# A change to a kernel

A Trainium2 kernel in raw Bass. Each change is traced through the code before it is run; then its result is given, and at the end why.

## The inputs

From the reference program:

~~~python
D_MODEL = 1024
BATCH = 1
SEQ = 128
DEPTH = 2
DEC_BATCH = 1
DEC_SEQ = 128
PAST_LEN = 128
GRID_W = 64
HEAD_DIM = 64
W_GROUP = D_MODEL // 4
H_GDN = W_GROUP // HEAD_DIM
H_RET = W_GROUP // HEAD_DIM
H_NAT = W_GROUP // HEAD_DIM
SC_WIDTH = W_GROUP
GDN_CONV = 3
SC_CONV = 3
CHUNK = 64
WIN_ROWS = 8
WIN_COLS = 16
QBLOCK = 128
ROPE_BASE = 10000.0
N_GROUPS = 4
EXPERTS_PER_GROUP = 8
N_EXPERTS = N_GROUPS * EXPERTS_PER_GROUP
TOP_K = 2
EXPERT_FF = 256
EPS = 1e-6
IN_SIZES = (3 * W_GROUP, W_GROUP, 2 * H_GDN, 2 * H_GDN, 3 * W_GROUP, W_GROUP, 3 * W_GROUP, 3 * SC_WIDTH)
IN_WIDTH = 3 * W_GROUP + W_GROUP + 4 * H_GDN + 4 * W_GROUP + 3 * W_GROUP + 3 * SC_WIDTH
kernel_name = 'hybrid_diffusion_parallel_heads_step'
~~~

The reference program's inputs, by name, type and shape:

~~~text
x_prompt: float32 [1, 128, 1024]
x_sample: float32 [1, 128, 1024]
state_gdn: float32 [1, 2, 2, 4, 64, 64]
state_ret: float32 [1, 2, 2, 4, 64, 64]
cache_nat_k: float32 [1, 2, 128, 4, 64]
cache_nat_v: float32 [1, 2, 128, 4, 64]
c: float32 [1, 1024]
c_ctx: float32 [1024]
ada_w: float32 [2, 1024, 6144]
ada_b: float32 [2, 6144]
norm_mix_w: float32 [2, 1024]
norm_ffn_w: float32 [2, 1024]
w_in: float32 [2, 1024, 3600]
gdn_conv_w: float32 [2, 3, 768]
gdn_a_log: float32 [2, 2, 4]
gdn_dt_bias: float32 [2, 2, 4]
gdn_norm_w: float32 [2, 64]
ret_gamma_logit: float32 [2, 2, 4]
nat_q_norm_w: float32 [2, 64]
nat_k_norm_w: float32 [2, 64]
nat_rpb: float32 [2, 4, 15, 31]
sc_conv_w: float32 [2, 3, 256]
w_out: float32 [2, 1024, 1024]
router_group_w: float32 [2, 1024, 4]
router_group_b: float32 [2, 4]
router_expert_w: float32 [2, 1024, 32]
router_expert_b: float32 [2, 32]
moe_w_gate: float32 [2, 32, 1024, 256]
moe_w_up: float32 [2, 32, 1024, 256]
moe_w_down: float32 [2, 32, 256, 1024]
~~~

## The kernel

This version passes the check below. Parts that the changes do not touch are left out, as marked.

~~~python
import math
from contextlib import ExitStack
import numpy as np
import concourse.bass as bass
from concourse import mybir
F32 = mybir.dt.float32
I32 = mybir.dt.int32
F32R = mybir.dt.float32r
ACT = mybir.ActivationFunctionType
ALU = mybir.AluOpType
AX = mybir.AxisListType
P = 128
D_MODEL, DEPTH = 1024, 2
KT = D_MODEL // P
NS = 2
TOK = NS * P
HEADS, HD = 4, 64
GRID_W, WIN_ROWS, WIN_COLS = 64, 8, 16
N_GROUPS, PER_GROUP, FF = 4, 8, 256
N_EXPERTS = N_GROUPS * PER_GROUP
ROUTER = N_GROUPS + N_EXPERTS
EPS = 1e-6
BIG = 1e30
QK_SCALE = HD ** -0.5
LEVELS = 7
RING, SLOT = 4, 6144
ADA_SLOTS, IN_SLOTS, OUT_SLOTS = 8, 5, 3
HEAD_SLOTS = ADA_SLOTS + IN_SLOTS + OUT_SLOTS
ADA_TILES = 6
ADA_FIRST = 3
ADA_UNITS = ADA_TILES * KT
def ada_piece(s, level):
    own = ADA_FIRST + (2 if s == 0 else 4)
    if level < 0:
        return own, 0, 2 * ADA_UNITS // 3
    if level == 0:
        return own, 2 * ADA_UNITS // 3, ADA_UNITS // 3
    if s == 0:
        return ADA_FIRST + 3, (level - 1) * (ADA_UNITS // 6), ADA_UNITS // 6
    return None, 0, 0
def ada_load(i):
    return i if i < ADA_FIRST else i + IN_SLOTS
def in_load(i):
    return ADA_FIRST + i
def out_load(i):
    return ADA_SLOTS + IN_SLOTS + i
TOKCOLS = 16 + 2 * HEADS * HD
OUT_TILES = (4, 2, 2)
assert HEAD_SLOTS % RING == 0 and N_EXPERTS % RING == 0
def layout(*parts):
    at, out = 0, {}
    for name, width in parts:
        out[name] = slice(at, at + width)
        at += width
    return out, at
CONST, CONST_W = layout(
# ... lines 57 to 60 left out
PARAM, PARAM_W = layout(
# ... lines 62 to 65 left out
ARENA, ARENA_W = layout(
# ... lines 67 to 69 left out
GROUP_W = 8 * 512
PER = dict(
    ada_mm=8, ada_row=8, ada_tr=8, ada_dve=8, norm_sq=4, norm_mm=2, norm_rs=2, h_scaled=4, h_act=2, h_dve=2,
    proj_mm=15, proj_act=10, proj_dve=5, conv_dve=1, silu_act=1, sc_dve=1,
    sp_in=1, sp_act=1, gates_dve=1,
# ... lines 75 to 88 left out
    ht_hi=4, ht_lo=4, sel=1, ga_mm=8, ga_hi=8, ga_lo=8, cg_mm=1, cg_dve=1, st_mm=2, st_act=2,
# ... lines 90 to 92 left out
def build_trunk(nc, src, dst):
    with ExitStack() as ctx:
        def sb(name, *shape):
            return ctx.enter_context(nc.sbuf_tensor(name, list(shape), F32))
        def two_types(name, *shape):
            with nc.sbuf_tensor(name, list(shape), F32) as plain:
                pass
            rounded = ctx.enter_context(nc.sbuf_tensor(name + "_r", list(shape), F32R))
            return plain, rounded
        ring, ring_r = zip(*(two_types(f"ring{j}", P, SLOT) for j in range(RING)))
        xT = sb("xT", P, KT, TOK)
        hT, hT_r = two_types("hT", P, KT, TOK)
        const = sb("const", P, CONST_W)
        param, param_r = two_types("param", P, PARAM_W)
        arena, arena_r = two_types("arena", P, ARENA_W)
        condT = sb("condT", P, KT, NS)
        condp = sb("condp", P, KT, 2 * (ADA_TILES - 1) + 32)
        adaT = sb("adaT", P, 48, NS)
        scale1 = sb("scale1", P, 2, KT, NS)
        rstd = sb("rstd", P, TOK)
        adarow = rstd[:, 0:P]
        spx = sb("spx", P, 28)
        beta = sb("beta", P, 2, 8)
        nega = sb("nega", P, 8)
        gdec = sb("gdec", P, 2, 8)
# ... lines 118 to 124 left out
        state_flat = state[:].rearrange("p d j n -> p (d j n)")
        rt = state_flat[:, 0:2 * ROUTER].rearrange("p (s n) -> p s n", s=2)
        rs_ = state_flat[:, 2 * ROUTER:2 * ROUTER + 120]
        gin = state_flat[:, 0:32].rearrange("p (s n) -> p s n", s=2)
        comb = sb("comb", P, 2, N_EXPERTS)
        comb_flat = comb[:].rearrange("p s n -> p (s n)")
        spa, spe = comb_flat[:, 0:28], comb_flat[:, 28:56]
        most = ctx.enter_context(nc.sbuf_tensor("most", [P, 1], I32))
        ps = ctx.enter_context(nc.psum_tensor("ps", [P, 8, 512], F32))
        sem = {name: ctx.enter_context(nc.semaphore(name)) for name in PER}
        slot_in = [ctx.enter_context(nc.semaphore(f"slot_in{j}")) for j in range(RING)]
        const_in = ctx.enter_context(nc.semaphore("const_in"))
        cond_in = ctx.enter_context(nc.semaphore("cond_in"))
        cond_zero = ctx.enter_context(nc.semaphore("cond_zero"))
        cond_e = ctx.enter_context(nc.semaphore("cond_silu"))
        state_out = ctx.enter_context(nc.semaphore("state_out"))
        kv_out = ctx.enter_context(nc.semaphore("kv_out"))
        y_out = ctx.enter_context(nc.semaphore("y_out"))
        chain_dve = ctx.enter_context(nc.semaphore("chain_dve"))
        chain_act = ctx.enter_context(nc.semaphore("chain_act"))
        def C(name):
            return const[:, CONST[name]]
        def Q(name):
            return param[:, PARAM[name]]
        def A(name):
            return arena[:, ARENA[name]]
        def bc(ap, *shape):
            return ap.broadcast_to([P, *shape])
# ... lines 153 to 163 left out
        norm = A("norm")
# ... lines 165 to 169 left out
        def group(g, part):
            at = g0 + g * GROUP_W + part * 512
            return arena[:, at:at + 512].rearrange("p (h c) -> p h c", h=HEADS)
# ... lines 173 to 189 left out
        def three(ap):
            return ap.rearrange("p (k c) -> p k c", k=KT)
        def halves(ap):
            return ap.rearrange("p (b n) -> p b n", b=2)
# ... lines 194 to 201 left out
        ht_hi = param_r[:, PARAM["ck"].start:PARAM["ck"].start + 2048].rearrange("p (s n) -> p s n", s=2)
        ht_lo = h_lo.rearrange("p k t -> p (k t)").rearrange("p (s n) -> p s n", s=2)
        norm2 = arena[:, 0:2048]
# ... lines 205 to 213 left out
        after = [C("after_f"), C("after_b")]
# ... lines 215 to 218 left out
        def bank(b, width=512):
            return ps[:, b, 0:width]
        def heads(ap):
            return ap.rearrange("p (h c) -> p h c", h=HEADS)
        def unit_slot(v):
            return 1 + v // 3, slice(v % 3 * 2 * P, (v % 3 + 1) * 2 * P)
        def tiles768(ap, cols):
            return ap.rearrange("p (k n) -> p k n", k=KT)[:, :, cols]
        def proj_bank(u):
            return (u + 2) % 8
        block = ctx.enter_context(nc.Block())
        def rise(layer, name, n):
            return layer * PER[name] + n
        class Links:
            def __init__(self):
                self.count = 0
            def next(self):
                self.count += 1
                return self.count
            def restart(self):
                self.count = 0
        @block.sync
        def _(sp):
            sp.dma_start(condT[:], src["condT"]).then_inc(cond_in, 16)
            def ring_in(n, what):
                rows, width = what
                sp.dma_start(ring[n % RING][:, 0:width], rows).then_inc(slot_in[n % RING], 16)
            loads = [None] * HEAD_SLOTS
            for i in range(ADA_SLOTS):
                loads[ada_load(i)] = ("ada_w", i, SLOT, "ada_mm", i + 1)
            for i in range(IN_SLOTS):
                loads[in_load(i)] = ("w_feat", i - 1, SLOT, "proj_mm", 3 * i + 3)
            loads[in_load(0)] = ("w_tok", None, KT * TOKCOLS, "proj_mm", 3)
            for i in range(OUT_SLOTS):
                loads[out_load(i)] = ("w_out", sum(OUT_TILES[:i]) * KT * P, OUT_TILES[i] * KT * P, "out_mm", i + 1)
            def head_slot(l, i):
                name, part, width, _, _ = loads[i]
                if name == "w_tok":
                    return src[name][l], width
                if name == "w_out":
                    return src[name][l][:, part:part + width], width
                return src[name][l, part], width
            def slot_free(l, i):
                if i < HEAD_SLOTS:
                    _, _, _, name, n = loads[i]
                    sp.wait_ge(sem[name], rise(l, name, n))
                else:
                    sp.wait_ge(sem["down_mm"], rise(l, "down_mm", i - HEAD_SLOTS + 1))
            for l in range(DEPTH):
                for i in range(HEAD_SLOTS):
                    if i >= RING:
                        slot_free(l, i - RING)
                    elif l > 0:
                        slot_free(l - 1, HEAD_SLOTS + N_EXPERTS + i - RING)
                    ring_in(i, head_slot(l, i))
                    if l == 0 and i == 1:
                        sp.dma_start(const[:], src["const"]).then_inc(const_in, 16)
                    if l == 0 and i == 2:
                        sp.dma_start(xT[:], src["xT"]).then_inc(const_in, 16)
                    if i == RING - 1:
                        if l > 0:
                            sp.wait_ge(sem["layer_done"], l + 1)
                        sp.dma_start(param[:], src["param"][l]).then_inc(sem["param_dma"], 16)
                for e in range(RING):
                    slot_free(l, HEAD_SLOTS - RING + e)
                    ring_in(e, (src["moe"][l, e], SLOT))
                with sp.Fori(1, N_EXPERTS // RING) as turn:
                    e4 = turn * RING
                    for j in range(RING):
                        sp.wait_ge(sem["down_mm"], e4 + (l * PER["down_mm"] + j - RING + 1))
                        rows = src["moe"][l, bass.ds(e4 + j, 1)].rearrange("o p n -> (o p) n")
                        ring_in(j, (rows, SLOT))
            sp.wait_ge(sem["layer_done"], DEPTH + 1)
            sp.dma_start(dst["yT"], xT[:]).then_inc(y_out, 16)
            sp.wait_ge(y_out, 16)
        @block.tensor
        def _(pe):
            mm = nc.tensor.matmul
            def in_slot(l, i):
                pe.wait_ge(slot_in[i % RING], l * (16 * (HEAD_SLOTS + N_EXPERTS) // RING) + 16 * (i // RING + 1))
            with pe.Fori(0, DEPTH) as l:
                pe.wait_ge(cond_e, 1)
                pe.wait_ge(sem["layer_done"], rise(l, "layer_done", 1))
                def ada(i, bank_in, units=range(ADA_UNITS)):
                    if units[0] == 0:
                        in_slot(l, ada_load(i))
                    slot = ring[ada_load(i) % RING][:]
                    for u in units:
                        m, k = divmod(u, KT)
                        lead = 2 * (ADA_TILES - 1 - m)
                        j = 32 * (k % 4)
                        last = mm(ps[j:j + 32, bank_in, 0:P], condp[:, k, lead:lead + 32], slot[:, k * 768 + m * P:k * 768 + (m + 1) * P],
                                  start=u < 4, stop=u >= ADA_UNITS - 4, tile_position=(0, j), skip_group_check=True)
                    if units[-1] == ADA_UNITS - 1:
                        last.then_inc(sem["ada_mm"], 1)
                def ada_transpose(i, bank_out):
                    pe.wait_ge(const_in, 32)
                    pe.wait_ge(sem["ada_row"], rise(l, "ada_row", i + 1))
                    mm(ps[:, bank_out, 0:2 * ADA_TILES], adarow, C("fold"),
                       start=True, stop=True).then_inc(sem["ada_tr"], 1)
                for i in range(ADA_FIRST):
                    if i >= 2:
                        pe.wait_ge(sem["ada_row"], rise(l, "ada_row", i - 1))
                    ada(i, 6 + i % 2)
                    if i > 0:
                        if i > 1:
                            pe.wait_ge(sem["ada_dve"], rise(l, "ada_dve", i - 1))
                        ada_transpose(i - 1, 5)
                pe.wait_ge(sem["ada_dve"], rise(l, "ada_dve", ADA_FIRST - 1))
                ada_transpose(ADA_FIRST - 1, 5)
                def norm_sum(squares, part, bank_in, tiles):
                    pe.wait_ge(sem["norm_sq"], rise(l, "norm_sq", part))
                    for k in tiles:
                        last = mm(bank(bank_in, TOK), C("ones"), squares[:, k * TOK:(k + 1) * TOK], start=k == 0, stop=k == KT - 1)
                    if tiles[-1] == KT - 1:
                        last.then_inc(sem["norm_mm"], 1)
                norm_sum(norm, 1, 1, range(KT))
                pe.wait_ge(sem["h_act"], rise(l, "h_act", 1))
                pe.wait_ge(sem["h_dve"], rise(l, "h_dve", 1))
                slot = ring[in_load(0) % RING][:]
# ... lines 339 to 390 left out
                pe.wait_ge(sem["ada_dve"], rise(l, "ada_dve", ADA_FIRST + 1))
# ... lines 392 to 420 left out
                pe.wait_ge(sem["ada_dve"], rise(l, "ada_dve", ADA_FIRST + 2))
# ... lines 422 to 446 left out
                        pe.wait_ge(sem["ada_dve"], rise(l, "ada_dve", ADA_FIRST + 4))
# ... lines 448 to 534 left out
                            pe.wait_ge(sem["ada_dve"], rise(l, "ada_dve", i))
# ... lines 536 to 544 left out
                    pe.wait_ge(sem["ada_dve"], rise(l, "ada_dve", ADA_FIRST + 4 + s))
# ... lines 546 to 600 left out
                mm(ps[:, 1, 8:12], C("ones"), oh4[:, 1], start=False, stop=True).then_inc(sem["rank_mm"], 1)
                pe.wait_ge(const_in, 32)
                pe.wait_ge(sem["flag"], rise(l, "flag", 1))
                def split_products(out, slot_lo, at, x_hi, x_lo, start, stop):
                    hi, lo = w_hi[:, at:at + P], slot_lo[:, at:at + P]
                    mm(out, hi, x_hi, start=start, stop=False, skip_group_check=True)
                    mm(out, hi, x_lo, start=False, stop=False, skip_group_check=True)
                    return mm(out, lo, x_hi, start=False, stop=stop, skip_group_check=True)
                def first_products(e, j, which, name):
                    slot_lo = ring_r[j][:]
                    for fblk in range(2):
                        for k in range(KT):
                            last = split_products(ps[:, 4 + 2 * (j % 2) + which, fblk * TOK:(fblk + 1) * TOK], slot_lo,
                                                  which * 2048 + k * FF + fblk * P, h_hi[:, k, :], h_lo[:, k, :],
                                                  k == 0, k == KT - 1)
                    last.then_inc(sem[name], 1)
                def down(e, j, final):
                    slot_lo = ring_r[j][:]
                    for f8 in range(KT):
                        for kk in range(2):
                            last = split_products(ps[:, f8 // 2, (f8 % 2) * TOK:(f8 % 2 + 1) * TOK], slot_lo,
                                                  4096 + kk * D_MODEL + f8 * P, gated_hi[:, j % 2, kk, :], sg_lo[:, j % 2, kk, :],
                                                  False, final and f8 % 2 == 1 and kk == 1)
                    last.then_inc(sem["down_mm"], 1)
# ... lines 625 to 639 left out
                def gate_up(e, j, group, first_half):
                    hi = w_hi[:, 0:4096].rearrange("p (w k n) -> p k w n", w=2, k=KT)
                    lo = ring_r[j][:, 0:4096].rearrange("p (w k n) -> p k w n", w=2, k=KT)
                    out = bank((j % 2)).rearrange("p (w n) -> p w n", w=2)
                    for k in range(0, 4) if first_half else range(4, KT):
                        x_hi, x_lo = hg_hi[:, k, group:group + P], hg_lo[:, k, group:group + P]
                        mm(out, x_hi, hi[:, k], start=k == 0, stop=False)
                        mm(out, x_lo, hi[:, k], start=False, stop=False)
                        last = mm(out, x_hi, lo[:, k], start=False, stop=k == KT - 1)
                    last.then_inc(sem["half_mm" if first_half else "gu_mm"], 1)
# ... lines 650 to 678 left out
                    pe.wait_ge(sem["ht_hi"], rise(l, "ht_hi", 4))
# ... lines 680 to 710 left out
                        pe.sem_inc(sem[name], n)
                with pe.Else():
                    pe.wait_ge(sem["route_dve"], rise(l, "route_dve", 1))
                    for q in range(N_EXPERTS // 2):
                        b = q % 4
                        if q >= 4:
                            name = "cb_dve" if q % 2 else "cb_act"
# ... lines 718 to 740 left out
        def _(act):
            go = nc.scalar.activation
            act.wait_ge(cond_in, 16)
            act.wait_ge(cond_zero, 1)
            go(condp[:, :, 2 * (ADA_TILES - 1):2 * ADA_TILES], condT[:], ACT.Silu).then_inc(cond_e, 1)
            act.wait_ge(const_in, 32)
            with act.Fori(0, DEPTH) as l:
                links = Links()
                def norm_stats(n):
                    if n == 1:
                        act.wait_ge(sem["layer_done"], rise(l, "layer_done", 1))
                        go(norm, xT[:].rearrange("p k t -> p (k t)"), ACT.Square).then_inc(sem["norm_sq"], 1)
                    else:
                        at = 0
                        for i, tiles in enumerate(OUT_TILES):
                            act.wait_ge(sem["res_dve"], rise(l, "res_dve", i + 1))
                            go(norm2[:, at * TOK:(at + tiles) * TOK], xT[:, at:at + tiles, :].rearrange("p k t -> p (k t)"),
                               ACT.Square).then_inc(sem["norm_sq"], 1)
                            at += tiles
                    act.wait_ge(sem["norm_mm"], rise(l, "norm_mm", n))
                    go(rstd[:], bank(1 if n == 1 else 5, TOK), ACT.Ln, bias=EPS, scale=1.0 / D_MODEL).then_inc(chain_act, 1)
                    act.wait_ge(chain_act, links.next())
                    go(rstd[:], rstd[:], ACT.Exp, scale=-0.5).then_inc(sem["norm_rs"], 1)
                    act.wait_ge(sem["h_scaled"], rise(l, "h_scaled", 2 * n - 1))
                    which, sh = (0, 0) if n == 1 else (1, 24)
                    for k in range(4):
                        for s in range(NS):
                            t = hT[:, k, s * P:(s + 1) * P]
                            last = go(t, t, ACT.Identity, bias=adaT[:, sh + k, s:s + 1], scale=scale1[:, which, k, s:s + 1])
                    last.then_inc(sem["h_act"], 1)
                def ada_rows(i, bank_in):
                    act.wait_ge(sem["ada_mm"], rise(l, "ada_mm", i + 1))
                    if i > 0:
                        act.wait_ge(sem["ada_tr"], rise(l, "ada_tr", i))
                    go(adarow, ps[:, bank_in, 0:P], ACT.Copy).then_inc(sem["ada_row"], 1)
                for i in range(ADA_FIRST):
                    ada_rows(i, 6 + i % 2)
                norm_stats(1)
                act.wait_ge(sem["h_dve"], rise(l, "h_dve", 1))
                act.wait_ge(sem["h_act"], rise(l, "h_act", 1))
                go(ph_hi, hT[:], ACT.Copy).then_inc(sem["h_hi"], 1)
                def unit_high(v):
                    i, cols = unit_slot(v)
                    if v % 3 == 0:
                        n = in_load(i)
                        act.wait_ge(slot_in[n % RING], l * (16 * (HEAD_SLOTS + N_EXPERTS) // RING) + 16 * (n // RING + 1))
                    if v > 1:
                        act.wait_ge(sem["proj_mm"], rise(l, "proj_mm", v + 2))
                    go(pw_hi[v % 2], tiles768(ring[in_load(i) % RING][:], cols), ACT.Copy).then_inc(sem["p_hi"], 1)
                def copy_unit(u, out, how=ACT.Copy):
                    act.wait_ge(sem["proj_mm"], rise(l, "proj_mm", u + 1))
                    go(out, bank(proj_bank(u)), how).then_inc(sem["proj_act"], 1)
                unit_high(0)
                unit_high(1)
                act.wait_ge(sem["sp_in"], rise(l, "sp_in", 1))
                go(spe, spa, ACT.Exp, scale=-1.0).then_inc(chain_act, 1)
                act.wait_ge(chain_act, links.next())
                go(spe, spe, ACT.Ln, bias=1.0).then_inc(chain_act, 1)
                act.wait_ge(chain_act, links.next())
                go(beta[:], gin[:, :, 8:16], ACT.Exp, scale=-1.0).then_inc(chain_act, 1)
# ... lines 801 to 871 left out
                for s in range(NS):
# ... lines 873 to 886 left out
                    for b in range(1, LEVELS):
                        for g in range(2):
                            act.wait_ge(sem["inv_dmm"], rise(l, "inv_dmm", (s * LEVELS + b) * 2 + g + 1))
                            go(group(g, 5).rearrange("p h c -> p (h c)"), bank(2 + g), ACT.Copy).then_inc(sem["inv_dev"], 1)
                        if s == 0 and b == LEVELS - 1:
                            ada_rows(ADA_FIRST + 3, 6)
                act.wait_ge(sem["go_dve"], rise(l, "go_dve", 2))
                go(group(0, 3).rearrange("p h c -> p (h c)"), og.rearrange("p j s c -> p (j s c)"), ACT.Square).then_inc(sem["gn_sq"], 1)
                act.wait_ge(sem["gn_mm"], rise(l, "gn_mm", 1))
                t = group(0, 4).rearrange("p h c -> p (h c)")
                go(t, bank(7), ACT.Ln, bias=EPS, scale=1.0 / HD).then_inc(chain_act, 1)
                act.wait_ge(chain_act, links.next())
                go(t, t, ACT.Exp, scale=-0.5).then_inc(sem["gn_rs"], 1)
                def high(e, j, part, name, freed=None):
                    if part == 0:
                        act.wait_ge(slot_in[j], (l * ((HEAD_SLOTS + N_EXPERTS) // RING) + HEAD_SLOTS // RING + 1) * 16 + (e - j) * (16 // RING))
                    if freed:
                        act.wait_ge(sem[freed], rise(l, freed, e))
                    at = part * 2048
                    go(w_hi[:, at:at + 2048], ring[j][:, at:at + 2048], ACT.Copy).then_inc(sem[name], 1)
                act.wait_ge(sem["gn_out"], rise(l, "gn_out", 1))
                high(0, 0, 0, "hi_gate")
                high(0, 0, 1, "hi_up")
                norm_stats(2)
                act.wait_ge(sem["route_d1"], rise(l, "route_d1", 1))
                go(rs_[:, 0:8], rs_[:, 0:8], ACT.Exp).then_inc(sem["route_exp1"], 1)
                act.wait_ge(sem["route_d2"], rise(l, "route_d2", 1))
# ... lines 914 to 916 left out
                def step(e, j, first=1, ahead=2):
                    if ahead > 0:
                        act.wait_ge(sem["gate_mm"], rise(l, "gate_mm", e + 2))
                        if first > 0:
                            act.wait_ge(sem["down_mm"], rise(l, "down_mm", e))
                        go(sg[:, (j + 1) % 2].rearrange("p f t -> p (f t)"), bank(4 + 2 * ((j + 1) % 2)), ACT.Silu).then_inc(sem["silu"], 1)
                    if ahead > 1:
                        high(e + 2, (j + 2) % RING, 0, "hi_gate", "gate_mm")
                        high(e + 2, (j + 2) % RING, 1, "hi_up", "up_mm")
                    if ahead > 0:
                        act.wait_ge(sem["act_dve"], rise(l, "act_dve", e + 2))
                        go(gated_hi[:, (j + 1) % 2].rearrange("p f t -> p (f t)"), sg[:, (j + 1) % 2].rearrange("p f t -> p (f t)"),
                           ACT.Copy).then_inc(sem["act_hi"], 1)
                        high(e + 1, (j + 1) % RING, 2, "hi_down", "down_mm" if first >= 0 else None)
                def high_half(e, j, name, freed, part):
                    if part == 0:
                        act.wait_ge(slot_in[j], (l * ((HEAD_SLOTS + N_EXPERTS) // RING) + HEAD_SLOTS // RING + 1) * 16 + (e - j) * (16 // RING))
                    act.wait_ge(sem[freed], rise(l, freed, e))
                    cols = slice(part * 1024, part * 1024 + 1024)
                    go(w_hi[:, 0:4096].rearrange("p (w n) -> p w n", w=2)[:, :, cols],
                       ring[j][:, 0:4096].rearrange("p (w n) -> p w n", w=2)[:, :, cols], ACT.Copy).then_inc(sem[name], 1)
                def gathered_step(e, i, turn, ahead=2):
                    if ahead > 1:
                        high_half(e + 2, (i + 2) % RING, "hi_a", "half_mm", 0)
                    if ahead > 0:
                        act.wait_ge(sem["gu_mm"], rise(l, "gu_mm", e + 2))
                        go(g_silu[:, (i + 1) % 2], bank((i + 1) % 2, FF), ACT.Silu).then_inc(sem["g_silu"], 1)
                    if ahead > 1:
                        high_half(e + 2, (i + 2) % RING, "hi_b", "gu_mm", 1)
                    if i == PER_GROUP - 1:
                        act.wait_ge(sem["down_mm"], rise(l, "down_mm", e + 1))
                        go(hg_hi[:, :, bass.ds(turn * P, P)], ps[:, 4:6, :].rearrange("p b (k c) -> p (b k) c", c=P), ACT.Copy).then_inc(sem["yg_hi"], 1)
                for n in range(4):
                    act.wait_ge(sem["ht_mm"], rise(l, "ht_mm", n + 1))
                    go(ht_hi[:, n // 2, (n % 2) * 512:(n % 2 + 1) * 512], bank(2 + n), ACT.Copy).then_inc(sem["ht_hi"], 1)
# ... lines 952 to 987 left out
        def _(dve):
            V = nc.vector
            tt, ts, stt, copy = V.tensor_tensor, V.tensor_scalar, V.scalar_tensor_tensor, V.tensor_copy
            V.memset(natm[:], 0.0).then_inc(sem["layer_done"], 1)
            dve.wait_ge(const_in, 32)
            with dve.Fori(0, DEPTH) as l:
                links = Links()
                dve.wait_ge(sem["layer_done"], rise(l, "layer_done", 1))
                dve.wait_ge(sem["param_dma"], rise(l, "param_dma", 16))
                tt(Q("nat_bias").rearrange("p (a c) -> p a c", c=GRID_W), Q("nat_bias").rearrange("p (a c) -> p a c", c=GRID_W),
                          bc(C("colmask").unsqueeze(1), 2 * HEADS, GRID_W), ALU.add).then_inc(chain_dve, 1)
                dve.wait_ge(chain_dve, links.next())
                def ada_columns(i, bank_out):
                    dve.wait_ge(sem["ada_tr"], rise(l, "ada_tr", i + 1))
                    m = slice(ADA_TILES * i, ADA_TILES * (i + 1))
                    tt(adaT[:, m, :], ps[:, bank_out, 0:2 * ADA_TILES].rearrange("p (m s) -> p m s", s=NS),
                       bc(Q("ada_b")[:, m].unsqueeze(2), ADA_TILES, NS), ALU.add).then_inc(sem["ada_dve"], 1)
                def norm_scale(n, at, name):
                    stt(scale1[:, n], adaT[:, at:at + KT, :], 1.0, bc(Q(name).unsqueeze(2), KT, NS), ALU.add, ALU.mult).then_inc(chain_dve, 1)
                    dve.wait_ge(chain_dve, links.next())
                for i in range(ADA_FIRST):
                    ada_columns(i, 5)
                dve.wait_ge(sem["ada_dve"], rise(l, "ada_dve", ADA_FIRST))
                norm_scale(0, 8, "norm_mix")
                def modulate(n):
                    dve.wait_ge(sem["norm_rs"], rise(l, "norm_rs", n))
                    for half in range(2):
                        k4 = slice(4 * half, 4 * half + 4)
                        tt(hT[:, k4, :], xT[:, k4, :], bc(rstd[:].unsqueeze(1), 4, TOK), ALU.mult).then_inc(sem["h_scaled"], 1)
                    dve.wait_ge(sem["h_scaled"], rise(l, "h_scaled", 2 * n))
                    which, sh = (0, 0) if n == 1 else (1, 24)
                    for k in range(4, KT):
                        for s in range(NS):
                            t = hT[:, k, s * P:(s + 1) * P]
                            last = ts(t, t, scale1[:, which, k, s:s + 1], adaT[:, sh + k, s:s + 1], ALU.mult, ALU.add)
                    last.then_inc(sem["h_dve"], 1)
# ... lines 1024 to 1035 left out
                gam = param[:, PARAM["gamma_cols"].start:PARAM["gamma_rows"].stop]
                ts(spx[:, 16:28], gam, -1.0, None, ALU.mult).then_inc(chain_dve, 1)
                dve.wait_ge(chain_dve, links.next())
                stt(spa, spx[:], -1.0, spx[:], ALU.mult, ALU.max).then_inc(sem["sp_in"], 1)
                dve.wait_ge(sem["h_hi"], rise(l, "h_hi", 1))
                tt(h_lo, hT[:], ph_hi, ALU.subtract).then_inc(sem["h_lo"], 1)
                def unit_low(v):
                    dve.wait_ge(sem["p_hi"], rise(l, "p_hi", v + 1))
                    i, cols = unit_slot(v)
                    tt(tiles768(ring_r[in_load(i) % RING][:], cols), tiles768(ring[in_load(i) % RING][:], cols), pw_hi[v % 2],
                       ALU.subtract).then_inc(sem["p_lo"], 1)
                def conv_tap(tap, out, inp, taps, tiles):
                    for m in range(tiles):
                        k = taps[:, 3 * m + tap:3 * m + tap + 1]
                        t = inp[:, m, :, tap:tap + P]
                        o = out(m)
                        last = ts(o, t, k, None, ALU.mult) if tap == 0 else stt(o, t, k, o, ALU.mult, ALU.add)
                    return last
# ... lines 1054 to 1063 left out
                conv_tap(2, *gdn_taps).then_inc(sem["conv_dve"], 1)
                unit_low(6)
                dve.wait_ge(sem["sp_act"], rise(l, "sp_act", 1))
                stt(spx[:], spx[:], 0.0, spe, ALU.max, ALU.add).then_inc(chain_dve, 1)
                dve.wait_ge(chain_dve, links.next())
                stt(gdec[:], spx[:, 0:16].rearrange("p (s n) -> p s n", s=2), -1.0, bc(nega[:].unsqueeze(1), 2, 8), ALU.mult, ALU.mult)
                tt(gneg[:], spx[:, 0:16].rearrange("p (s n) -> p s n", s=2), bc(nega[:].unsqueeze(1), 2, 8), ALU.mult)
                ts(lg[:], spx[:, 16:28], -1.0, None, ALU.mult)
                ts(beta[:], beta[:], 1.0, None, ALU.add).then_inc(chain_dve, 1)
                dve.wait_ge(chain_dve, links.next())
                V.reciprocal(beta[:], beta[:]).then_inc(chain_dve, 1)
# ... lines 1075 to 1080 left out
                dve.wait_ge(sem["proj_mm"], rise(l, "proj_mm", 13))
                copy(A("sb"), bank(proj_bank(12))).then_inc(sem["proj_dve"], 1)
                dve.wait_ge(sem["silu_act"], rise(l, "silu_act", 1))
                dve.wait_ge(sem["proj_mm"], rise(l, "proj_mm", 14))
                tt(norm[:, 0:1024], A("qkv")[:, 0:1024], A("qkv")[:, 0:1024], ALU.mult)
                dve.wait_ge(sem["proj_act"], rise(l, "proj_act", 5))
                tt(norm[:, 1024:2048], A("natqk"), A("natqk"), ALU.mult).then_inc(sem["qk_sq"], 1)
                dve.wait_ge(sem["proj_mm"], rise(l, "proj_mm", 15))
                dve.wait_ge(sem["proj_act"], rise(l, "proj_act", 10))
# ... lines 1090 to 1092 left out
                for tap in range(3):
                    conv_tap(tap, lambda m: hT[:, 6 + m, :].rearrange("p (s t) -> p s t", s=2), ub, Q("conv_sc"), 2).then_inc(chain_dve, 1)
                    dve.wait_ge(chain_dve, links.next())
                mix_sc = hT[:, 6:8, :].rearrange("p m t -> p (m t)")
                tt(mix_sc, mix_sc, A("sb"), ALU.mult).then_inc(sem["sc_dve"], 1)
# ... lines 1098 to 1152 left out
                def states(out, first):
                    for i in range(2):
                        lo = slice(64 * i, 64 * i + 64)
                        last = copy(out[lo], ps[lo, first:first + 2, :].rearrange("p d (j n) -> p d j n", j=2)[:, :, :, 192 * i:192 * i + HD])
                    return last
# ... lines 1158 to 1243 left out
                gn = group(0, 3).rearrange("p h c -> p (h c)")
                stt(gn, og.rearrange("p j s c -> p (j s c)"), Q("gdn_norm"), group(0, 4).rearrange("p h c -> p (h c)"), ALU.mult, ALU.mult).then_inc(chain_dve, 1)
                dve.wait_ge(chain_dve, links.next())
                tt(hT[:, 0:2, :].rearrange("p m t -> p (m t)"), gn, zg, ALU.mult).then_inc(sem["gn_out"], 1)
                def residual(gate, tiles):
                    for f in tiles:
                        for s in range(NS):
                            t = xT[:, f, s * P:(s + 1) * P]
                            last = stt(t, ps[:, f // 2, (f % 2) * TOK + s * P:(f % 2) * TOK + (s + 1) * P],
                                       adaT[:, gate + f, s:s + 1], t, ALU.mult, ALU.add)
                    return last
                def low(e, j, part, name, made):
                    dve.wait_ge(sem[made], rise(l, made, e + 1))
                    at = part * 2048
                    tt(ring_r[j][:, at:at + 2048], ring[j][:, at:at + 2048], w_hi[:, at:at + 2048], ALU.subtract).then_inc(sem[name], 1)
                low(0, 0, 0, "lo_gate", "hi_gate")
                low(0, 0, 1, "lo_up", "hi_up")
                for i, tiles in enumerate(OUT_TILES):
                    dve.wait_ge(sem["out_mm"], rise(l, "out_mm", i + 1))
                    residual(16, range(sum(OUT_TILES[:i]), sum(OUT_TILES[:i]) + tiles)).then_inc(sem["res_dve"], 1)
                dve.wait_ge(sem["ada_dve"], rise(l, "ada_dve", ADA_SLOTS))
                norm_scale(1, 32, "norm_ffn")
                dve.wait_ge(sem["res_dve"], rise(l, "res_dve", OUT_SLOTS))
                modulate(2)
                dve.wait_ge(sem["route_mm"], rise(l, "route_mm", 1))
# ... lines 1269 to 1272 left out
                dve.wait_ge(state_out, l * 32 + 32)
                tt(rt, ps[:, 0, 0:128].rearrange("p (s n) -> p s n", s=2)[:, :, 0:ROUTER], bc(Q("router_b").unsqueeze(1), 2, ROUTER), ALU.add).then_inc(chain_dve, 1)
                dve.wait_ge(chain_dve, links.next())
                V.tensor_reduce(gm, rt[:, :, 0:4], AX.X, ALU.max).then_inc(chain_dve, 1)
                dve.wait_ge(chain_dve, links.next())
                tt(gd, rt[:, :, 0:4], bc(gm.unsqueeze(2), 2, 4), ALU.subtract).then_inc(chain_dve, 1)
                dve.wait_ge(chain_dve, links.next())
                stt(tmp4, gd, 0.0, bc(prio4.unsqueeze(1), 2, 4), ALU.is_ge, ALU.mult).then_inc(sem["route_d1"], 1)
                dve.wait_ge(sem["route_d1"], rise(l, "route_d1", 1))
                V.tensor_reduce(pick, tmp4, AX.X, ALU.max).then_inc(chain_dve, 1)
                dve.wait_ge(chain_dve, links.next())
                tt(oh4, tmp4, bc(pick.unsqueeze(2), 2, 4), ALU.is_equal).then_inc(sem["route_oh"], 1)
# ... lines 1285 to 1288 left out
                dve.wait_ge(chain_dve, links.next())
                V.tensor_reduce(els, by_group.rearrange("p s g n -> p s n g"), AX.X, ALU.add).then_inc(chain_dve, 1)
                dve.wait_ge(chain_dve, links.next())
                for n, (m, oh) in enumerate(((m1, oh1), (m2, oh2))):
# ... lines 1293 to 1355 left out
                def low_half(e, j, name, made, part):
                    dve.wait_ge(sem[made], rise(l, made, e))
                    cols = slice(part * 1024, part * 1024 + 1024)
                    raw_w, low_w, high_w = (a.rearrange("p (w n) -> p w n", w=2)[:, :, cols]
                                            for a in (ring[j][:, 0:4096], ring_r[j][:, 0:4096], w_hi[:, 0:4096]))
                    tt(low_w, raw_w, high_w, ALU.subtract).then_inc(sem[name], 1)
# ... lines 1362 to 1387 left out
                        dve.wait_ge(sem["ht_hi"], rise(l, "ht_hi", n + 1))
# ... lines 1389 to 1411 left out
                    last.then_inc(sem["layer_done"], 1)
# ... lines 1413 to 1429 left out
                    residual(40, range(KT)).then_inc(sem["layer_done"], 1)
# ... lines 1431 to 1433 left out
        def _(pool):
            G = nc.gpsimd
# ... lines 1436 to 1438 left out
                pool.wait_ge(sem["layer_done"], rise(l, "layer_done", 1))
# ... lines 1440 to 1499 left out
def constants():
# ... lines 1501 to 1503 left out
    def put(name, a):
        c[:, CONST[name]] = a
# ... lines 1506 to 1513 left out
    half = HD // 4
# ... lines 1515 to 1527 left out
    put("colmask", np.tile(np.where(inside, 0.0, -BIG), (P // GRID_W, 1)))
# ... lines 1529 to 1538 left out
def kernel(x_prompt, x_sample, state_gdn, state_ret, cache_nat_k, cache_nat_v, c, c_ctx,
# ... lines 1540 to 1545 left out
    A = np.asarray
    def feat(a):
        a = A(a)
        return np.swapaxes(a.reshape(*a.shape[:-1], -1, P), -1, -2)
    def rows(a):
        a = A(a)
        return np.moveaxis(a.reshape(*a.shape[:-2], -1, P, a.shape[-1]), -3, -2)
    x = np.stack([A(x_prompt)[0], A(x_sample)[0]])
    xT = np.ascontiguousarray(x.reshape(NS, P, KT, P).transpose(3, 2, 0, 1)).reshape(P, KT, TOK)
    condT = np.ascontiguousarray(feat(np.stack([A(c_ctx), A(c)[0]])).transpose(1, 2, 0))
# ... lines 1556 to 1558 left out
    at = np.concatenate([[0], np.cumsum(sizes)])
# ... lines 1560 to 1572 left out
    def put(name, a):
        par[:, :, PARAM[name]] = a
    def everywhere(a):
        return np.broadcast_to(A(a).reshape(DEPTH, 1, -1), (DEPTH, P, A(a)[0].size))
    def pair(a):
        return np.concatenate([A(a), A(a)], 1)[:, :, None]
# ... lines 1579 to 1616 left out
    src = {n: nc.dram_tensor(f"in_{n}", list(a.shape), F32, kind="ExternalInput").ap() for n, a in arrays.items()}
    outs = dict(yT=(P, KT, TOK), nkT=(DEPTH, P, 2, P), nv=(DEPTH, P, 2, 2, HD), s_ret=(DEPTH, P, 4 * HD), s_gdn=(DEPTH, P, 4 * HD))
    dst = {n: nc.dram_tensor(f"out_{n}", list(shape), F32, kind="ExternalOutput").ap() for n, shape in outs.items()}
# ... lines 1620 to 1622 left out
    def state(a):
        return np.asarray(a).reshape(DEPTH, 2, HD, 2, 2, HD).transpose(0, 3, 4, 1, 2, 5).reshape(1, DEPTH, 2, HEADS, HD, HD)
# ... lines 1625 to 1629 left out
~~~

## The check

Each version is built for the chip and then run in the instruction-level simulator with its race detector on. The run must end, and the outputs must be finite and agree with the reference within bounds. A version can fail by a data race, a semaphore race, a deadlock, NaN or inf, wrong values, a read of memory that it has not written, or a refusal by the build. The simulator fills memory that was never written with NaN and refuses most reads of bytes that still belong to an earlier tile. The race detector takes semaphore waits and drains, with what follows from them, as order. Queue order serves between TensorE's matmuls and transposes, except in the row-tile case below; on another engine it does not order a compute instruction's write after an earlier compute instruction's read, whatever the distance. It also counts as data races, when nothing orders them, two engines on one PSUM bank and 32-partition quadrant, reads included; two matmuls from different row tiles of one tiling mode into one bank and quadrant; and two Pool instructions in which different Q7 cores both read or both write the same 16 partitions, the cores being counted from each operand's start partition. A wait on an engine's compute instruction covers its earlier compute instructions. Most reads of SBUF or PSUM bytes last written under another tensor's name are refused, padding included.

## Change 1, to the kernel above

~~~diff
--- before.py
+++ after.py
@@ -105,13 +105,12 @@
         const = sb("const", P, CONST_W)
         param, param_r = two_types("param", P, PARAM_W)
         arena, arena_r = two_types("arena", P, ARENA_W)
-        condT = sb("condT", P, KT, NS)
         condp = sb("condp", P, KT, 2 * (ADA_TILES - 1) + 32)
         adaT = sb("adaT", P, 48, NS)
         scale1 = sb("scale1", P, 2, KT, NS)
         rstd = sb("rstd", P, TOK)
-        adarow = rstd[:, 0:P]
-        spx = sb("spx", P, 28)
+        condT = rstd[:, 0:KT * NS].rearrange("p (k s) -> p k s", k=KT)
+        adarow = sb("adarow", P, P)
         beta = sb("beta", P, 2, 8)
         nega = sb("nega", P, 8)
         gdec = sb("gdec", P, 2, 8)
@@ -125,6 +124,7 @@
         state_flat = state[:].rearrange("p d j n -> p (d j n)")
         rt = state_flat[:, 0:2 * ROUTER].rearrange("p (s n) -> p s n", s=2)
         rs_ = state_flat[:, 2 * ROUTER:2 * ROUTER + 120]
+        spx = state_flat[:, 32:60]
         gin = state_flat[:, 0:32].rearrange("p (s n) -> p s n", s=2)
         comb = sb("comb", P, 2, N_EXPERTS)
         comb_flat = comb[:].rearrange("p s n -> p (s n)")
@@ -239,7 +239,7 @@
                 self.count = 0
         @block.sync
         def _(sp):
-            sp.dma_start(condT[:], src["condT"]).then_inc(cond_in, 16)
+            sp.dma_start(condT, src["condT"]).then_inc(cond_in, 16)
             def ring_in(n, what):
                 rows, width = what
                 sp.dma_start(ring[n % RING][:, 0:width], rows).then_inc(slot_in[n % RING], 16)
@@ -271,10 +271,9 @@
                     elif l > 0:
                         slot_free(l - 1, HEAD_SLOTS + N_EXPERTS + i - RING)
                     ring_in(i, head_slot(l, i))
-                    if l == 0 and i == 1:
+                    if l == 0 and i == 0:
+                        sp.dma_start(xT[:], src["xT"]).then_inc(const_in, 16)
                         sp.dma_start(const[:], src["const"]).then_inc(const_in, 16)
-                    if l == 0 and i == 2:
-                        sp.dma_start(xT[:], src["xT"]).then_inc(const_in, 16)
                     if i == RING - 1:
                         if l > 0:
                             sp.wait_ge(sem["layer_done"], l + 1)
@@ -314,25 +313,26 @@
                 def ada_transpose(i, bank_out):
                     pe.wait_ge(const_in, 32)
                     pe.wait_ge(sem["ada_row"], rise(l, "ada_row", i + 1))
-                    mm(ps[:, bank_out, 0:2 * ADA_TILES], adarow, C("fold"),
+                    mm(ps[:, bank_out, 0:2 * ADA_TILES], adarow[:], C("fold"),
                        start=True, stop=True).then_inc(sem["ada_tr"], 1)
+                def norm_sum(squares, part, bank_in, tiles):
+                    pe.wait_ge(sem["norm_sq"], rise(l, "norm_sq", part))
+                    for k in tiles:
+                        last = mm(bank(bank_in, TOK), C("ones"), squares[:, k * TOK:(k + 1) * TOK], start=k == 0, stop=k == KT - 1)
+                    if tiles[-1] == KT - 1:
+                        last.then_inc(sem["norm_mm"], 1)
                 for i in range(ADA_FIRST):
                     if i >= 2:
                         pe.wait_ge(sem["ada_row"], rise(l, "ada_row", i - 1))
                     ada(i, 6 + i % 2)
+                    if i == 0:
+                        norm_sum(norm, 1, 1, range(KT))
                     if i > 0:
                         if i > 1:
                             pe.wait_ge(sem["ada_dve"], rise(l, "ada_dve", i - 1))
                         ada_transpose(i - 1, 5)
                 pe.wait_ge(sem["ada_dve"], rise(l, "ada_dve", ADA_FIRST - 1))
                 ada_transpose(ADA_FIRST - 1, 5)
-                def norm_sum(squares, part, bank_in, tiles):
-                    pe.wait_ge(sem["norm_sq"], rise(l, "norm_sq", part))
-                    for k in tiles:
-                        last = mm(bank(bank_in, TOK), C("ones"), squares[:, k * TOK:(k + 1) * TOK], start=k == 0, stop=k == KT - 1)
-                    if tiles[-1] == KT - 1:
-                        last.then_inc(sem["norm_mm"], 1)
-                norm_sum(norm, 1, 1, range(KT))
                 pe.wait_ge(sem["h_act"], rise(l, "h_act", 1))
                 pe.wait_ge(sem["h_dve"], rise(l, "h_dve", 1))
                 slot = ring[in_load(0) % RING][:]
@@ -711,6 +711,7 @@
                         pe.sem_inc(sem[name], n)
                 with pe.Else():
                     pe.wait_ge(sem["route_dve"], rise(l, "route_dve", 1))
+                    pe.wait_ge(sem["ht_hi"], rise(l, "ht_hi", 4))
                     for q in range(N_EXPERTS // 2):
                         b = q % 4
                         if q >= 4:
@@ -742,26 +743,26 @@
             go = nc.scalar.activation
             act.wait_ge(cond_in, 16)
             act.wait_ge(cond_zero, 1)
-            go(condp[:, :, 2 * (ADA_TILES - 1):2 * ADA_TILES], condT[:], ACT.Silu).then_inc(cond_e, 1)
+            go(condp[:, :, 2 * (ADA_TILES - 1):2 * ADA_TILES], condT, ACT.Silu).then_inc(cond_e, 1)
             act.wait_ge(const_in, 32)
             with act.Fori(0, DEPTH) as l:
                 links = Links()
-                def norm_stats(n):
-                    if n == 1:
-                        act.wait_ge(sem["layer_done"], rise(l, "layer_done", 1))
-                        go(norm, xT[:].rearrange("p k t -> p (k t)"), ACT.Square).then_inc(sem["norm_sq"], 1)
-                    else:
-                        at = 0
-                        for i, tiles in enumerate(OUT_TILES):
-                            act.wait_ge(sem["res_dve"], rise(l, "res_dve", i + 1))
-                            go(norm2[:, at * TOK:(at + tiles) * TOK], xT[:, at:at + tiles, :].rearrange("p k t -> p (k t)"),
-                               ACT.Square).then_inc(sem["norm_sq"], 1)
-                            at += tiles
+                act.wait_ge(sem["layer_done"], rise(l, "layer_done", 1))
+                go(norm, xT[:].rearrange("p k t -> p (k t)"), ACT.Square).then_inc(sem["norm_sq"], 1)
+                def square_sums():
+                    at = 0
+                    for i, tiles in enumerate(OUT_TILES):
+                        act.wait_ge(sem["res_dve"], rise(l, "res_dve", i + 1))
+                        go(norm2[:, at * TOK:(at + tiles) * TOK], xT[:, at:at + tiles, :].rearrange("p k t -> p (k t)"),
+                           ACT.Square).then_inc(sem["norm_sq"], 1)
+                        at += tiles
+                def inverse_rms(n):
                     act.wait_ge(sem["norm_mm"], rise(l, "norm_mm", n))
                     go(rstd[:], bank(1 if n == 1 else 5, TOK), ACT.Ln, bias=EPS, scale=1.0 / D_MODEL).then_inc(chain_act, 1)
                     act.wait_ge(chain_act, links.next())
                     go(rstd[:], rstd[:], ACT.Exp, scale=-0.5).then_inc(sem["norm_rs"], 1)
-                    act.wait_ge(sem["h_scaled"], rise(l, "h_scaled", 2 * n - 1))
+                def modulate(n):
+                    act.wait_ge(sem["h_scaled"], rise(l, "h_scaled", n + 1))
                     which, sh = (0, 0) if n == 1 else (1, 24)
                     for k in range(4):
                         for s in range(NS):
@@ -772,10 +773,12 @@
                     act.wait_ge(sem["ada_mm"], rise(l, "ada_mm", i + 1))
                     if i > 0:
                         act.wait_ge(sem["ada_tr"], rise(l, "ada_tr", i))
-                    go(adarow, ps[:, bank_in, 0:P], ACT.Copy).then_inc(sem["ada_row"], 1)
-                for i in range(ADA_FIRST):
+                    go(adarow[:], ps[:, bank_in, 0:P], ACT.Copy).then_inc(sem["ada_row"], 1)
+                ada_rows(0, 6)
+                inverse_rms(1)
+                for i in range(1, ADA_FIRST):
                     ada_rows(i, 6 + i % 2)
-                norm_stats(1)
+                modulate(1)
                 act.wait_ge(sem["h_dve"], rise(l, "h_dve", 1))
                 act.wait_ge(sem["h_act"], rise(l, "h_act", 1))
                 go(ph_hi, hT[:], ACT.Copy).then_inc(sem["h_hi"], 1)
@@ -907,7 +910,9 @@
                 act.wait_ge(sem["gn_out"], rise(l, "gn_out", 1))
                 high(0, 0, 0, "hi_gate")
                 high(0, 0, 1, "hi_up")
-                norm_stats(2)
+                square_sums()
+                inverse_rms(2)
+                modulate(2)
                 act.wait_ge(sem["route_d1"], rise(l, "route_d1", 1))
                 go(rs_[:, 0:8], rs_[:, 0:8], ACT.Exp).then_inc(sem["route_exp1"], 1)
                 act.wait_ge(sem["route_d2"], rise(l, "route_d2", 1))
@@ -1003,17 +1008,19 @@
                     tt(adaT[:, m, :], ps[:, bank_out, 0:2 * ADA_TILES].rearrange("p (m s) -> p m s", s=NS),
                        bc(Q("ada_b")[:, m].unsqueeze(2), ADA_TILES, NS), ALU.add).then_inc(sem["ada_dve"], 1)
                 def norm_scale(n, at, name):
-                    stt(scale1[:, n], adaT[:, at:at + KT, :], 1.0, bc(Q(name).unsqueeze(2), KT, NS), ALU.add, ALU.mult).then_inc(chain_dve, 1)
-                    dve.wait_ge(chain_dve, links.next())
-                for i in range(ADA_FIRST):
-                    ada_columns(i, 5)
-                dve.wait_ge(sem["ada_dve"], rise(l, "ada_dve", ADA_FIRST))
-                norm_scale(0, 8, "norm_mix")
+                    return stt(scale1[:, n], adaT[:, at:at + KT, :], 1.0, bc(Q(name).unsqueeze(2), KT, NS), ALU.add, ALU.mult)
                 def modulate(n):
                     dve.wait_ge(sem["norm_rs"], rise(l, "norm_rs", n))
-                    for half in range(2):
-                        k4 = slice(4 * half, 4 * half + 4)
-                        tt(hT[:, k4, :], xT[:, k4, :], bc(rstd[:].unsqueeze(1), 4, TOK), ALU.mult).then_inc(sem["h_scaled"], 1)
+                    if n == 1:
+                        tt(hT[:], xT[:], bc(rstd[:].unsqueeze(1), KT, TOK), ALU.mult).then_inc(sem["h_scaled"], 1)
+                        for i in range(ADA_FIRST):
+                            ada_columns(i, 5)
+                        dve.wait_ge(sem["ada_dve"], rise(l, "ada_dve", ADA_FIRST))
+                        norm_scale(0, 8, "norm_mix").then_inc(sem["h_scaled"], 1)
+                    else:
+                        for half in range(2):
+                            k4 = slice(4 * half, 4 * half + 4)
+                            tt(hT[:, k4, :], xT[:, k4, :], bc(rstd[:].unsqueeze(1), 4, TOK), ALU.mult).then_inc(sem["h_scaled"], 1)
                     dve.wait_ge(sem["h_scaled"], rise(l, "h_scaled", 2 * n))
                     which, sh = (0, 0) if n == 1 else (1, 24)
                     for k in range(4, KT):
@@ -1036,7 +1043,7 @@
                 gam = param[:, PARAM["gamma_cols"].start:PARAM["gamma_rows"].stop]
                 ts(spx[:, 16:28], gam, -1.0, None, ALU.mult).then_inc(chain_dve, 1)
                 dve.wait_ge(chain_dve, links.next())
-                stt(spa, spx[:], -1.0, spx[:], ALU.mult, ALU.max).then_inc(sem["sp_in"], 1)
+                stt(spa, spx, -1.0, spx, ALU.mult, ALU.max).then_inc(sem["sp_in"], 1)
                 dve.wait_ge(sem["h_hi"], rise(l, "h_hi", 1))
                 tt(h_lo, hT[:], ph_hi, ALU.subtract).then_inc(sem["h_lo"], 1)
                 def unit_low(v):
@@ -1064,7 +1071,7 @@
                 conv_tap(2, *gdn_taps).then_inc(sem["conv_dve"], 1)
                 unit_low(6)
                 dve.wait_ge(sem["sp_act"], rise(l, "sp_act", 1))
-                stt(spx[:], spx[:], 0.0, spe, ALU.max, ALU.add).then_inc(chain_dve, 1)
+                stt(spx, spx, 0.0, spe, ALU.max, ALU.add).then_inc(chain_dve, 1)
                 dve.wait_ge(chain_dve, links.next())
                 stt(gdec[:], spx[:, 0:16].rearrange("p (s n) -> p s n", s=2), -1.0, bc(nega[:].unsqueeze(1), 2, 8), ALU.mult, ALU.mult)
                 tt(gneg[:], spx[:, 0:16].rearrange("p (s n) -> p s n", s=2), bc(nega[:].unsqueeze(1), 2, 8), ALU.mult)
@@ -1262,7 +1269,8 @@
                     dve.wait_ge(sem["out_mm"], rise(l, "out_mm", i + 1))
                     residual(16, range(sum(OUT_TILES[:i]), sum(OUT_TILES[:i]) + tiles)).then_inc(sem["res_dve"], 1)
                 dve.wait_ge(sem["ada_dve"], rise(l, "ada_dve", ADA_SLOTS))
-                norm_scale(1, 32, "norm_ffn")
+                norm_scale(1, 32, "norm_ffn").then_inc(chain_dve, 1)
+                dve.wait_ge(chain_dve, links.next())
                 dve.wait_ge(sem["res_dve"], rise(l, "res_dve", OUT_SLOTS))
                 modulate(2)
                 dve.wait_ge(sem["route_mm"], rise(l, "route_mm", 1))
~~~

### Trace

1. Hunks in order.
 - Buffers: `condT` becomes `rstd[:, 0:16]` viewed as [8, 2]; `adarow` gets its own 128 columns; `spx` becomes `state_flat[:, 32:60]`.
 - SP: `condT` is passed as a view. `xT` and `const` are loaded after ring load 0, both on `const_in`.
 - PE: `adarow[:]` as operand; `norm_sum(norm, 1, 1, ...)` moves behind `ada(0, 6)` (bank 1, `norm_sq`, `norm_mm`). The `Else` branch gains a wait on `ht_hi`.
 - ACT: `norm_stats` is split. The square runs at the layer head, `inverse_rms(1)` after `ada_rows(0, 6)`, `modulate(1)` after the other ada rows. The `h_scaled` wait is now `n + 1`. The second norm calls three pieces in turn.
 - DVE: `norm_scale` returns its instruction; `modulate(1)` scales all of `hT`, then runs the three `ada_columns` and `norm_scale(0)`. `spx` loses its `[:]`; `norm_scale(1)` gets its chain pair outside.

2. `condT` in `rstd`. The DMA writes 16 columns under the name `rstd`, and ACT reads them after `act.wait_ge(cond_in, 16)`. The view is [P, 8, 2], the source shape. Does the later `go(rstd[:], bank(1...), ACT.Ln...)` overwrite them while the Silu reads? ACT queue order does not cover that. The Silu increments `cond_e`; PE does `pe.wait_ge(cond_e, 1)` before any matmul; `norm_sum` raises `norm_mm`; ACT waits for `norm_mm` 1 before the Ln. That chain closes the write after read, and no ada row lands in `rstd` any more.

3. `adarow`. ACT writes it and PE reads it after `ada_row` i+1. Row i > 0 waits `ada_tr` i, so the previous transpose has read it. For row 0 of layer 1, the last transpose of layer 0 raised `ada_tr` 8, DVE turned it into `ada_dve` 8 and waited for that before `norm_scale(1, ...)`, and `layer_done` comes later. ACT now waits `layer_done` at the layer head. Closed. Three changed tensors give plus 512 bytes, minus 64 and minus 112 before padding; growth is small and the full total cannot be formed.

4. `spx` in `state`. Columns 32 to 59 do not meet `gin` (0 to 31). They meet `rt` (0 to 71) but not `rs_` (72 to 191). Is a value lost before its last read? The last reads are `gdec`, `gneg` and `lg`, followed by `ts(beta...)` with a `chain_dve` increment and a wait, which covers all three. `states(...)` and `rt` are written far later. `gin` is still read by ACT's beta Exp, issued after `spe`, so the tensor already serves as scratch over that stretch.

5. The next layer's first printed write there is `ts(spx[:, 16:28], gam, ...)`. Earlier `rt` reads and the state DMA must be over. DVE waited `state_out` at `l * 32 + 32` before writing `rt`, and waits its own `layer_done` l+1 at the head. The writes of `spx[:, 0:16]` are in left-out lines; the changed base still carries the name `state`, so nothing is read under another name.

6. `const` and `xT`. Both add 16 to `const_in`, and every printed wait asks for 32, so their order is immaterial. `norm_sum` now runs before any PE wait on `const_in` in layer 0. Is `C("ones")` there? PE waits `norm_sq` 1, raised by the ACT square after `act.wait_ge(const_in, 32)`. The constants have landed.

7. Dry run of the head, l = 0. The DVE memset gives `layer_done` 1. PE: ada(0, bank 6), `ada_mm` 1; waits `norm_sq` 1; sums into bank 1, `norm_mm` 1; ada(1, bank 7), `ada_mm` 2; waits `ada_row` 1; transpose 0 into bank 5, `ada_tr` 1. ACT: square, `norm_sq` 1; row 0, `ada_row` 1; Ln, Exp, `norm_rs` 1. DVE: waits `norm_rs` 1, multiplies, `h_scaled` 1; waits `ada_tr` 1, `ada_dve` 1.

8. Middle and end of the head. ACT row 1 needs `ada_mm` 2 and `ada_tr` 1, giving `ada_row` 2. PE ada(2, bank 6) had `ada_row` 1, so bank 6 has been read; it then waits `ada_dve` 1 before transpose 1, giving `ada_tr` 2. ACT row 2 needs `ada_mm` 3 and `ada_tr` 2. PE waits `ada_dve` 2 and runs transpose 2 after `ada_row` 3. DVE reaches `ada_dve` 3. PE's wait for `ada_dve` 1 now hangs on `norm_rs`, but `norm_mm` was already issued before it, so there is no cycle. Loads 0, 1 and 2 need no freed slot in layer 0, and `param` waits for nothing there.

9. `h_scaled`. First norm: multiply gives 1, `norm_scale(0)` gives 2, and both ACT (`n + 1` = 2) and DVE (`2 * n` = 2) wait for 2. Does 2 cover `hT`, `adaT` and `scale1`? All earlier DVE writes are covered by a wait on the later instruction. Second norm: halves give 3 and 4; ACT waits 3 for tiles 0 to 3, DVE waits 4. The sum is 4, as `PER` says. Layer 1 runs 5, 6, 7, 8. One engine raises them in order.

10. DVE chain. `norm_scale(0)` drops both its increment and its `links.next()`, so the two counts shift together. `norm_scale(0)` reads `adaT` after the wait for `ada_dve` 3. `norm_scale(1)` keeps one increment and one wait. ACT's Ln keeps its pair. How the chain is reset per layer is left out, but increments and waits still pair.

11. Bank 1 in layer 1. Could the earlier sum meet a reader from layer 0? `residual(40, ...)` reads banks 0 to 3 before `layer_done`, which PE waits for. ACT reads are covered too: `norm_sq` 5 comes from an ACT instruction after all its layer 0 work. After the Ln reads bank 1, PE waits `h_act` 1 before projections; the accumulator in bank 6 is a different zero region. The sum starts with `start=k == 0`.

12. `norm` in layer 1. ACT overwrites that arena part right after `layer_done`. Expert matmuls on arena operands precede `down_mm`, the residual and `layer_done`; the other branch also ends in `last.then_inc(sem["layer_done"], 1)`. The old place had extra waits only through PE, SP and DVE, whose layer 0 work on that arena part `layer_done` follows. Pool lines are left out; no Pool wait was removed. DVE's early write of `hT` sits behind the same `layer_done` plus `norm_rs`, and it writes 8 tiles of 256, the broadcast shape.

13. The `Else` wait. Does `ht_hi` reach 4 per layer on this path? The ACT loop `for n in range(4)` stands at the layer's own indentation, outside a branch, and raises it 4 times after `ht_mm`. Its banks are 2 to 5, while the `Else` products use banks `q % 4`. So the wait orders ACT's reads of banks 2 and 3 before PE writes them. Could it hang? ACT needs `ht_mm` for that loop before any branch of its own, so PE likely issued those products before its branch too; those PE lines are left out. `PER` has `ht_hi=4`, so layer 1 waits for 8.

14. Second norm. ACT runs the three squares, then waits `norm_mm` 2, then Ln on bank 5, the old order. `rstd` is rewritten after ACT passed `h_scaled` 2, which covers DVE's first read of it.

15. No fault was found. The riskiest new access is the Ln write to `rstd` over the bytes holding `condT`, closed by `pe.wait_ge(cond_e, 1)` ahead of the sum that raises `norm_mm`. Next come the new `ht_hi` wait, closed by the unconditional ACT loop, and `spx` in `state`, partly in left-out lines. The forecast is a pass.

Verdict before the run: it passes the check (chance of passing: 90 in 100).

### Result

The version passed the check.

## Why change 1 passed

A near version was refused by the build:

~~~text
AssertionError: ran out of SBUF while allocating tensor comb (dt.float32[128, 2, 32]); need 256B, have 128B (base=229216, top=229344)
  line 1628, in kernel: build_trunk(nc, src, dst)
  line 129, in build_trunk: comb = sb("comb", P, 2, N_EXPERTS)
  line 96, in sb: return ctx.enter_context(nc.sbuf_tensor(name, list(shape), F32))
~~~

From that version to this one:

~~~diff
--- before.py
+++ after.py
@@ -106,11 +106,10 @@
         param, param_r = two_types("param", P, PARAM_W)
         arena, arena_r = two_types("arena", P, ARENA_W)
-        condT = sb("condT", P, KT, NS)
         condp = sb("condp", P, KT, 2 * (ADA_TILES - 1) + 32)
         adaT = sb("adaT", P, 48, NS)
         scale1 = sb("scale1", P, 2, KT, NS)
         rstd = sb("rstd", P, TOK)
+        condT = rstd[:, 0:KT * NS].rearrange("p (k s) -> p k s", k=KT)
         adarow = sb("adarow", P, P)
-        spx = sb("spx", P, 28)
         beta = sb("beta", P, 2, 8)
         nega = sb("nega", P, 8)
@@ -126,4 +125,5 @@
         rt = state_flat[:, 0:2 * ROUTER].rearrange("p (s n) -> p s n", s=2)
         rs_ = state_flat[:, 2 * ROUTER:2 * ROUTER + 120]
+        spx = state_flat[:, 32:60]
         gin = state_flat[:, 0:32].rearrange("p (s n) -> p s n", s=2)
         comb = sb("comb", P, 2, N_EXPERTS)
@@ -240,5 +240,5 @@
         @block.sync
         def _(sp):
-            sp.dma_start(condT[:], src["condT"]).then_inc(cond_in, 16)
+            sp.dma_start(condT, src["condT"]).then_inc(cond_in, 16)
             def ring_in(n, what):
                 rows, width = what
@@ -744,5 +744,5 @@
             act.wait_ge(cond_in, 16)
             act.wait_ge(cond_zero, 1)
-            go(condp[:, :, 2 * (ADA_TILES - 1):2 * ADA_TILES], condT[:], ACT.Silu).then_inc(cond_e, 1)
+            go(condp[:, :, 2 * (ADA_TILES - 1):2 * ADA_TILES], condT, ACT.Silu).then_inc(cond_e, 1)
             act.wait_ge(const_in, 32)
             with act.Fori(0, DEPTH) as l:
@@ -1044,5 +1044,5 @@
                 ts(spx[:, 16:28], gam, -1.0, None, ALU.mult).then_inc(chain_dve, 1)
                 dve.wait_ge(chain_dve, links.next())
-                stt(spa, spx[:], -1.0, spx[:], ALU.mult, ALU.max).then_inc(sem["sp_in"], 1)
+                stt(spa, spx, -1.0, spx, ALU.mult, ALU.max).then_inc(sem["sp_in"], 1)
                 dve.wait_ge(sem["h_hi"], rise(l, "h_hi", 1))
                 tt(h_lo, hT[:], ph_hi, ALU.subtract).then_inc(sem["h_lo"], 1)
@@ -1072,5 +1072,5 @@
                 unit_low(6)
                 dve.wait_ge(sem["sp_act"], rise(l, "sp_act", 1))
-                stt(spx[:], spx[:], 0.0, spe, ALU.max, ALU.add).then_inc(chain_dve, 1)
+                stt(spx, spx, 0.0, spe, ALU.max, ALU.add).then_inc(chain_dve, 1)
                 dve.wait_ge(chain_dve, links.next())
                 stt(gdec[:], spx[:, 0:16].rearrange("p (s n) -> p s n", s=2), -1.0, bc(nega[:].unsqueeze(1), 2, 8), ALU.mult, ALU.mult)
~~~

The change could most easily have broken on SBUF space, because `adarow = sb("adarow", P, P)` takes 512 bytes per partition. The near version had that buffer and also kept `condT = sb("condT", P, KT, NS)` (64 bytes) and `spx = sb("spx", P, 28)` (112 bytes). The message puts it at base 229216 with top 229344: 128 bytes left where `comb` needs 256.

This version makes both tensors views, which frees 176 bytes before padding. Counted without padding, `comb` then ends at 229296 and `most` (4 bytes) at 229300, 44 bytes below the top. Dropping `condT` alone, 64 bytes, would not cover the 128 missing. The deciding limit comes from the message.

The views are sound by the code. `condT` in `rstd` is read by the Silu that raises `cond_e`. PE's `pe.wait_ge(cond_e, 1)` precedes the sum that raises `norm_mm`, and the Ln that overwrites `rstd` waits for that. `spx` takes columns 32 to 59 of `state_flat`, beside `gin` in 0 to 31. Its last printed reads end before the `chain_dve` wait after `ts(beta[:], ...)`, ahead of the printed write of `rt`.

On a chip. No chip run of this version is shown, and a pass in the simulator leaves that open.

The trace in hindsight. The forecast was right. Steps 2 and 4 decided the aliasing, and their numbers hold on recount. Step 3 gave plus 512, minus 64 and minus 112, a net 336 bytes, but stopped at "the full total cannot be formed". The message now shows that this sum was the tight point, with 44 bytes left before padding. Steps 5, 12 and 13 rested partly on left-out lines: the writes of `spx[:, 0:16]`, the expert operands and Pool work, and the place of the products that raise `ht_mm`. The pass settles those doubts for the simulator's run. The kernel above has no `ht_hi` wait in its `Else` branch and passes; change 1 without that wait is not shown.

To carry over. When a change gives an aliased buffer its own SBUF tensor, weigh the new bytes against those freed elsewhere. For each tensor turned into a view to pay for it, find the wait that puts its last read before the host buffer's next write.
